# A change to a kernel

A Trainium2 kernel in raw Bass. Each change is traced through the code before it is run; then its result is given, and at the end why.

## The inputs

From the reference program:

~~~python
D_MODEL = 4096
BATCH = 1
SEQ = 256
DEPTH = 1
DEC_BATCH = 8
DEC_SEQ = 8
PAST_LEN = 2048
PAGE_SIZE = 128
W_A = D_MODEL // 4
W_B = D_MODEL // 2
W_C = D_MODEL // 4
MIX = W_A + W_B + W_C
CONV_A = 3
CONV_B = 4
LRU_HEADS = 16
LRU_HD = W_B // LRU_HEADS
LRU_C = 8.0
S5_GROUP = 16
S5_G = W_C // S5_GROUP
S5_P = 64
EPS = 1e-6
SPLITS = (W_A, W_A, W_A, W_A, W_B, W_B, W_C, W_C)
IN_COLS = 4 * W_A + 2 * W_B + 2 * W_C
kernel_name = "hybrid_conv_rglru_s5_decoder_step"
~~~

The reference program's inputs, by name, type and shape:

~~~text
x_prompt: float32 [1, 256, 4096]
x_sample: float32 [8, 8, 4096]
c_prompt: float32 [1, 4096]
c_sample: float32 [8, 4096]
state_conv_a: float32 [1, 8, 2, 1024]
state_conv_b: float32 [1, 8, 3, 2048]
state_lru_h: float32 [1, 8, 2048]
state_s5_re: float32 [1, 8, 64, 64]
state_s5_im: float32 [1, 8, 64, 64]
g_norm: float32 [1, 4096]
w_ada: float32 [1, 4096, 12288]
b_ada: float32 [1, 12288]
w_in: float32 [1, 4096, 10240]
w_conv_a: float32 [1, 3, 1024]
b_conv_a: float32 [1, 1024]
w_conv_b: float32 [1, 4, 2048]
b_conv_b: float32 [1, 2048]
w_rg: float32 [1, 16, 128, 128]
b_rg: float32 [1, 16, 128]
w_ig: float32 [1, 16, 128, 128]
b_ig: float32 [1, 16, 128]
lru_lambda: float32 [1, 2048]
s5_lambda_re: float32 [1, 64, 64]
s5_lambda_im: float32 [1, 64, 64]
s5_log_dt: float32 [1, 64]
s5_b_re: float32 [1, 64, 64, 16]
s5_b_im: float32 [1, 64, 64, 16]
s5_c_re: float32 [1, 64, 16, 64]
s5_c_im: float32 [1, 64, 16, 64]
s5_d: float32 [1, 64, 16]
w_glu: float32 [1, 1024, 1024]
b_glu: float32 [1, 1024]
w_out: float32 [1, 4096, 4096]
g_final: float32 [4096]
~~~

## The kernel

This version passes the check below. Parts that the changes do not touch are left out, as marked.

~~~python
from contextlib import ExitStack
import concourse.bass as bass
import numpy as np
from concourse import mybir
F32 = mybir.dt.float32
F32R = mybir.dt.float32r
ALU = mybir.AluOpType
ACT = mybir.ActivationFunctionType
P = 128
D = 4096
KT = D // P
TP, DB, DS = 256, 8, 8
T = TP + DB * DS
W_A, W_B, W_C = D // 4, D // 2, D // 4
S5_P, S5_I = 64, 16
EPS = 1e-6
COLS = 512
SLAB = 2 * COLS
BLK = COLS // P
# ... lines 20 to 34 stand in the diff
XW = PB - 3
C_BADA, C_G, C_WCA, C_BCA, C_WCB, C_BCB = 0, 96, 128, 152, 160, 224
# ... lines 37 to 48 left out
        self.sem, self.base, self.local = sem, 0, 0
# ... lines 50 to 55 left out
    def enter(self, i, per):
        self.start, self.per = self.now(), per
        self.base, self.local = self.start + i * per, 0
    def leave(self, n):
        assert self.local == self.per, (self.sem.name, self.local, self.per)
        self.base, self.local = self.start + n * self.per, 0
def build(nc, a):
    ctx = ExitStack()
    with ctx:
        def sem(name):
            return ctx.enter_context(nc.semaphore(name))
        ORIGIN, WORDS = 16512, 53208
        def at(name, off, *shape, dt=F32):
            n = int(np.prod(shape))
            assert off + n <= WORDS, name
            t = nc.alloc_sbuf_tensor_at(name, [P, *shape], dt, offset=ORIGIN + 4 * off)
            return t
# ... lines 73 to 78 left out
        NC_ = 8 * SW
        o_act = take(NC_ + 24 * T)
# ... lines 81 to 83 left out
        X = at("x", o_act, KT, T)
        ACTS = at("acts", o_act, NC_ + 24 * T)
        H_HI = at("h_hi", o_h, KT, T, dt=F32R)
        H_LO = at("h_lo", o_h + KT * T, KT, T, dt=F32R)
        RAW = at("w_raw", o_raw, RING, SLAB)
# ... lines 89 to 94 stand in the diff
        SEL, ONES = SELONES[:, 0:9], SELONES[:, 9:9 + P]
        o_s5h0 = take(512)
# ... lines 97 to 117 left out
        MASK = at("s5_mask", s + 2560, SW)
        STEP = at("s5_step", s + 2888, SW)
# ... lines 120 to 125 stand in the diff
        HRI = at("s5_h", s + 4200, 2, SW)
        o_b = o_act + NC_ + 8 * T
        o_s5 = o_b + NC_
        SG = at("silu_c", o_b, 8, SW)
# ... lines 130 to 138 left out
        Y_HI = at("y_hi", s, 8, SW, dt=F32R)
        Y_LO = at("y_lo", s + NC_, 8, SW, dt=F32R)
        ZG = at("z_glu", o_pad, BLK, SW)
        WG = at("w_gates", s, BLK, 2, P)
        PADB = at("pad_b", s + 1024, BLK, PB)
        SGB = at("silu_b", s + 1024, BLK, T)
        XB = at("xb", s + 2416, BLK, XW)
        R = at("lru_r", s + 3792, 2, XW)
        IG = at("lru_i", s + 4480, 2, XW)
        AA = at("lru_a", s + 5168, 2, XW)
        TH = at("lru_t", s + 5856, 2, XW)
# ... lines 150 to 155 left out
        CST = ACTS[:, 0:NC_].rearrange("p (n w) -> p n w", w=SW)
        CSTS = CST[:, :, TP:SW].rearrange("p n (s w) -> p n s w", w=DS + 1)
# ... lines 158 to 160 left out
        BROWS = BROW[:, :, TP:T].rearrange("p n (s w) -> p n s w", w=DS)
        SGS = SG[:, :, TP:SW].rearrange("p n (s w) -> p n s w", w=DS + 1)
        PADAS = PADA[:, :, 2 + TP:PA].rearrange("p n (s w) -> p n s w", w=DS + 2)
        PADBS = PADB[:, :, 3 + TP:PB].rearrange("p n (s w) -> p n s w", w=DS + 3)
        XS = X[:, :, TP:T].rearrange("p n (s w) -> p n s w", w=DS)
        HTS = HT[:, :, TP:T].rearrange("p n (s w) -> p n s w", w=DS)
# ... lines 167 to 176 stand in the diff
            sem, ["w_hi_done", "w_lo_done", "slab_done", "bank_done", "bank_free"])
        sq_done, sqa_done, sum_done, root_done, rstd_done = map(
# ... lines 179 to 191 stand in the diff
                  "hs_out", "lru_staged"])
        out_b, bg_done, convb_staged = sem("out_b"), sem("bg_done"), sem("convb_staged")
        mix_hi_done, mix_lo_done, x_back, gacc_done, gacc_out, gsel_done, gmod_done = map(
            sem, ["mix_hi_done", "mix_lo_done", "x_back", "gacc_done", "gacc_out", "gsel_done", "gmod_done"])
        y_done2, ysq_done, ysum_done, yroot, rstd2_done, fin_dve, fin_pool, out_y = map(
            sem, ["res_done", "ysq_done", "ysum_done", "yroot", "rstd2_done", "fin_dve", "fin_pool", "out_y"])
        ysq_used, lru_act, staged_a, c_done, fin_act = map(sem, ["ysq_used", "lru_act", "staged_a", "c_done", "fin_act"])
# ... lines 199 to 206 left out
        def _(sp):
            for one in from_one:
# ... lines 209 to 221 stand in the diff
            sp.wait_ge(bg_done, 4 + 1)
            sp.wait_ge(lru_staged, 8 + 1)
            sp.wait_ge(convb_staged, 4)
            for n in range(RING):
                sp.dma_start(ADA2[:, n], a["ada"][2 * ADA_J * SPG + n]).then_inc(gate_landed[n], 16)
            with sp.Fori(0, N_O * SPG // RING - 1) as r:
                for n in range(RING):
                    sp.wait_ge(w_lo_done, SLAB_O + r * RING + n + 1)
                    sp.dma_start(RAW[:, n], a["w"][SLAB_O + (r + 1) * RING + n]).then_inc(w_landed[n], 16)
                    sp.wait_ge(gate_used, r * RING + n + 1)
                    sp.dma_start(ADA2[:, n], a["ada"][2 * ADA_J * SPG + (r + 1) * RING + n]).then_inc(
                        gate_landed[n], 16)
            for g in range(FIN_DVE):
                sp.wait_ge(fin_dve, g + 1)
                sp.dma_start(a["y"][g], X[:, 4 * g:4 * g + 4]).then_inc(out_y, 16)
            for g in range(FIN_DVE, ADA_J):
# ... lines 238 to 264 stand in the diff
            pe.wait_ge(sqa_done, 8)
# ... lines 266 to 297 stand in the diff
                            pe.wait_ge(bbu_ready, u + 1)
                        pe.wait_ge(bu_used, 4 * u + j + 1)
                        r = slice(32 * j, 32 * j + 32)
                        mm(A0[0][:, 0:SW], BBU[r, 0, :], UU[r, :], start=True, stop=True)
                        mm(A0[1][:, 0:SW], BBU[r, 1, :], UU[r, :], start=True, stop=True).then_inc(bu_done, 1)
                    if c in (6, 9, 12, 15):
# ... lines 304 to 309 left out
                        mm(A0[2][r, 0:SW], CC[:, 0, j, :], HRI[:, 0, :], start=True, stop=False)
                        mm(A0[2][r, 0:SW], CC[:, 1, j, :], HRI[:, 1, :], start=False, stop=True).then_inc(y_done, 1)
# ... lines 312 to 323 stand in the diff
                            pe.wait_ge(xb_ready, 2 * i + pr + 1)
                            pe.wait_ge(gates_used, 2 * i + pr + 1)
                            for hd in range(2):
                                for w in range(2):
                                    last = mm(A0[2 * w + hd][:, 0:XW], WG[:, 2 * pr + hd, w, :],
                                              XB[:, 2 * pr + hd, :], start=True, stop=True)
                            last.then_inc(gates_done, 1)
            per = [2] * 4 + [1] * 8 + [0] * 4
            with pe.Fori(0, N_O) as j:
                n = 0
# ... lines 334 to 340 stand in the diff
                            k = 2 * n + kk
                            r = 32 * (k % 4)
                            last = mm(A0[0][r:r + 32, :], CT[:, k, :], ADA2[:, n % RING, kk, :], start=k < 4,
                                      stop=k >= KT - 4)
                        last.then_inc(gate_used, 1)
                        n += 1
                    if c == 13:
                        pe.wait_ge(gacc_out, j + 1)
                        pe.wait_ge(gmod_done, j + 1)
                        for b in range(BLK):
                            last = mm(A0[1][:, 9 * b:9 * b + 9], ACC2[:, b * P:(b + 1) * P], SEL, start=True,
# ... lines 352 to 356 left out
        def _(act):
# ... lines 358 to 362 left out
            def hi(nb, c, first=False):
                act.wait_ge(w_landed[c % RING], 4 * nb + 16 * (c // RING + 1))
                if not first:
                    act.wait_ge(slab_done, nb + c + 1 - RING + 1)
                fn(W_HI[:, c % RING], RAW[:, c % RING].rearrange("p (k n) -> p k n", k=2), ACT.Copy).then_inc(
                    w_hi_done, 1)
            def bank_ready(q, b, nb_next):
                if b < BLK - 1:
                    act.wait_ge(bank_done, 3 * q + b + 1)
                else:
                    act.wait_ge(slab_done, nb_next + 1)
# ... lines 374 to 393 left out
            fn(T0[2][:], T0[2][:], ACT.Exp).then_inc(s5_act, 1)
            act.wait_ge(s5_dve, 2)
            fn(T0[6][:], T0[6][:], ACT.Exp).then_inc(s5_act, 1)
            act.wait_ge(small_in, 16 * 7)
            act.wait_ge(s5_dve, 3)
            fn(NEG8SP[:], NEG8SP[:], ACT.Exp).then_inc(s5_act, 1)
# ... lines 400 to 434 stand in the diff
                then(fn(TCOS[par][:], TCOS[par][:], ACT.Square))
                fn(TCOS[par][:], TCOS[par][:], ACT.Copy, scale=-2.0, bias=1.0)
                fn(TSIN[par][:], TSIN[par][:], ACT.Sin, scale=TWO_PI).then_inc(table_done, 1)
            tables(0, 0)
            with act.Fori(0, 2) as h:
                st.enter(h, 32)
# ... lines 441 to 447 stand in the diff
                            act.wait_ge(bu_done, 4 * u + 1)
                            fn(UU[:], CST[:, u, :], ACT.Copy)
                            fn(BBU[:], BB[:, u], ACT.Copy).then_inc(bbu_ready, 1)
                        if c == 5:
                            act.wait_ge(cc_in, 16 * (u + 1))
                            fn(CC[:, 1], CC[:, 1], ACT.Copy, scale=-1.0).then_inc(cc_ready, 1)
# ... lines 454 to 485 left out
            for i in range(4):
                fn(Y_HI[:, 2 * i:2 * i + 2, :], CST[:, 2 * i:2 * i + 2, :], ACT.Copy).then_inc(y_hi_done, 1)
            for c in range(AHEAD, AHEAD + 2 * SPGG):
                hi(SLAB_G, c)
                if c in (6, 10):
                    g = (c - 6) // 4
                    for b in range(BLK):
                        if b == 0 and g == 0:
# ... lines 494 to 500 stand in the diff
            def rows_out(i, pr):
                act.wait_ge(hs_done, 2 * i + pr + 1)
                for hd in range(2):
                    n = 4 * i + 2 * pr + hd
                    fn(BROW[:, n, 0:TP], R[:, hd, 0:TP], ACT.Copy)
                    last = fn(BROWS[:, n], R[:, hd, TP:XW].rearrange("p (s w) -> p s w", w=DS + 3)[:, :, 3:], ACT.Copy)
# ... lines 507 to 515 stand in the diff
                            act.wait_ge(gates_done, 2 * i + pr + 1 + 1)
                            act.wait_ge(hs_out, 2 * i + pr + 1)
                            act.wait_ge(lru_staged, 2 * i + pr + 1)
                            for w, buf, col in ((0, R, C_BRG), (1, IG, C_BIG)):
                                for hd in range(2):
                                    last = fn(buf[:, hd, :], A0[2 * w + hd][:, 0:XW], ACT.Sigmoid,
# ... lines 522 to 524 left out
                            for hd in range(2):
                                n8 = NEG8SP[:, bass.ds(4 * i + 2 * pr + hd, 1)]
                                fn(AA[:, hd, :], R[:, hd, :], ACT.Exp, scale=n8)
                                last = fn(TH[:, hd, :], R[:, hd, :], ACT.Tanh, scale=n8)
                            last.then_inc(lru_act, 1)
                            act.wait_ge(lru_act, 4 * i + 2 * pr + 1)
                            fn(R[:], AA[:], ACT.Square).then_inc(lru_act, 1)
                        if g == 1 and c in (12, 17):
                            pr = c // 17
                            act.wait_ge(root_in, 2 * i + pr + 1)
# ... lines 535 to 552 stand in the diff
                if i == 4:
# ... lines 554 to 556 left out
                dst = H_HI[:, 4 * i:4 * i + 4, :]
# ... lines 558 to 564 left out
            def group_o(j, last_group):
                nb = SLAB_O + j * SPG
                for c in range(AHEAD, SPG if last_group else AHEAD + SPG):
                    hi(nb, c)
                    if c == 15:
                        act.wait_ge(gate_used, 16 * (j + 1))
                        fn(ACC2[:], A0[0][:], ACT.Copy).then_inc(gacc_out, 1)
# ... lines 572 to 578 stand in the diff
                    act.wait_ge(ysq_used, 4 * j + max(b - 1, 0) + 1)
                    fn(SQO[:, b % 2, :], X[:, 4 * j + b, :], ACT.Square).then_inc(ysq_done, 1)
            with act.Fori(0, N_O - 1) as j:
# ... lines 582 to 585 left out
            for g in range(FIN_DVE, ADA_J):
                for b in range(BLK):
                    k = 4 * g + b
                    act.wait_ge(fin_pool, k - 4 * FIN_DVE + 1)
                    last = fn(X[:, k, :], X[:, k, :], ACT.Copy, scale=PAR[:, C_GF + k:C_GF + k + 1])
                last.then_inc(fin_act, 1)
        @block.vector
        def _(dve):
            tt, ts, stt = nc.vector.tensor_tensor, nc.vector.tensor_scalar, nc.vector.scalar_tensor_tensor
            st = dve_step
            MUL, ADD, SUB = ALU.mult, ALU.add, ALU.subtract
# ... lines 597 to 599 left out
            def lo(nb, c):
                dve.wait_ge(w_hi_done, nb + c + 1)
                tt(W_LO[:, c % RING], RAW[:, c % RING].rearrange("p (k n) -> p k n", k=2),
                   W_HI[:, c % RING].bitcast(F32), SUB).then_inc(w_lo_done, 1)
# ... lines 604 to 672 left out
            then(tt(MAG[:, w], FI[:, w], B_RE[:, w], MUL))
# ... lines 674 to 681 stand in the diff
                dve.wait_ge(h_hi_done, j + 1)
# ... lines 683 to 688 stand in the diff
                for kk in range(BLK):
                    ts(HT[:, kk, 0:TP], HT[:, kk, 0:TP], MOD[:, 1, kk, 0:1], MOD[:, 0, kk, 0:1], MUL, ADD)
                then(tt(HTS[:], HTS[:], MOD[:, 1, :, 1:9].unsqueeze(3).to_broadcast([P, BLK, DB, DS]), MUL))
                tt(HTS[:], HTS[:], MOD[:, 0, :, 1:9].unsqueeze(3).to_broadcast([P, BLK, DB, DS]), ADD).then_inc(
                    ht_done, 1)
# ... lines 694 to 705 stand in the diff
                qr, qi = Q[par][:, 0, :], Q[par][:, 1, :]
                bu_re, bu_im = A0[0][:, 0:SW], A0[1][:, 0:SW]
# ... lines 708 to 716 left out
                then(nc.vector.tensor_copy(Q[par][:, :, TP:SW:DS + 1], S5H0[:, t, :, :]))
                dve.wait_ge(coef_done, t + 1)
                nc.vector.tensor_tensor_scan(qr, COEF[:], qr, 0.0, MUL, ADD)
# ... lines 720 to 726 stand in the diff
                then(ts(AROWS[:, n], PADAS[:, b, :, 0:DS], col(C_WCA + n), col(C_BCA + n), MUL, ADD))
                for k in (1, 2):
                    stt(AROW[:, n, 0:TP], PADA[:, b, k:k + TP], col(C_WCA + 8 * k + n), AROW[:, n, 0:TP], MUL, ADD)
# ... lines 730 to 736 left out
            with dve.Fori(0, 2) as h:
                st.enter(h, 16 * 4 + 4 * 4 - 1)
                dve.wait_ge(pada_ready, h + 1)
                for m in range(4):
                    u = 4 * h + m
                    nb = SLAB_A + u * SPG
                    for c in range(AHEAD, AHEAD + SPG):
# ... lines 744 to 746 left out
                        if m == 2 and c in (5, 8, 11, 14):
# ... lines 748 to 759 stand in the diff
                    stt(CST[:, u, :], CST[:, u, :], col(C_S5D + u), A0[2][:, 0:SW], MUL, ADD).then_inc(y_sum, 1)
            st.leave(2)
            for i in range(4):
                dve.wait_ge(y_hi_done, i + 1)
                tt(Y_LO[:, 2 * i:2 * i + 2, :], CST[:, 2 * i:2 * i + 2, :], Y_HI[:, 2 * i:2 * i + 2, :].bitcast(F32),
                   SUB).then_inc(y_lo_done, 1)
            for c in range(AHEAD, AHEAD + 2 * SPGG):
# ... lines 767 to 773 stand in the diff
            def conv_b(i, hd):
                n = 4 * i + hd
                ins = ts(XB[:, hd, :], PADB[:, hd, 0:XW], col(C_WCB + n), col(C_BCB + n), MUL, ADD)
# ... lines 777 to 780 left out
            def lru(i, pr):
# ... lines 782 to 787 left out
                for hd in range(2):
                    last = nc.vector.tensor_tensor_scan(R[:, hd, :], AA[:, hd, :], TH[:, hd, :], 0.0, MUL, ADD)
                last.then_inc(hs_done, 1)
# ... lines 791 to 804 stand in the diff
                            pr = c // 17
                            dve.wait_ge(lru_act, 4 * i + 2 * pr + 2)
# ... lines 807 to 815 stand in the diff
            for i in range(8):
                dve.wait_ge(mix_hi_done, i + 1)
                dst, hi_ = H_LO[:, 4 * i:4 * i + 4, :], H_HI[:, 4 * i:4 * i + 4, :].bitcast(F32)
# ... lines 819 to 826 left out
            def group_o(j, last_group):
                for c in range(AHEAD, SPG + (2 if last_group else AHEAD)):
                    if c < SPG or not last_group:
                        lo(SLAB_O + j * SPG, c)
                    if c == 16:
                        dve.wait_ge(gsel_done, j + 1)
                        tt(MOD[:, 2], A0[1][:, 0:36].rearrange("p (b n) -> p b n", n=9),
# ... lines 834 to 840 stand in the diff
                then(tt(OTS[:], OTS[:], MOD[:, 2, :, 1:9].unsqueeze(3).to_broadcast([P, BLK, DB, DS]), MUL))
                rows = XS[:, bass.ds(4 * j, BLK)]
                tt(rows, rows, OTS[:], ADD).then_inc(y_done2, 1)
# ... lines 844 to 861 left out
        def _(pool):
            tt, ts, copy = nc.gpsimd.tensor_tensor, nc.gpsimd.tensor_scalar, nc.gpsimd.tensor_copy
            st = pool_step
            MUL, ADD, SUB = ALU.mult, ALU.add, ALU.subtract
            def wait(sem_, value):
                pool.wait_ge(sem_, value)
                if not isinstance(value, int):
                    pool.sem_inc(pool_passed, 1)
# ... lines 870 to 875 left out
            def frac(t, par):
                sin, cos = TSIN[par][:], TCOS[par][:]
                then(copy(TURN[:], MAGF[:, 1, bass.ds(t, 1)]))
                then(ts(sin, STEP[:], TURN[:], 1.0, MUL, MUL))
# ... lines 880 to 888 stand in the diff
            with pool.Fori(0, 2) as h:
                st.enter(h, 4 * (4 * 8 - 1))
                wait(ag_done, h + 1)
                pad_a(h)
                for m in range(4):
# ... lines 894 to 918 left out
                    if m == 2:
                        wait(conva_done, h + 1)
                        copy(STG_A[:, :, :, 0], PADA[:, :, TP:PA:DS + 2])
                        copy(STG_A[:, :, :, 1], PADA[:, :, TP + 1:PA:DS + 2]).then_inc(staged_a, 1)
                        wait(staged_a, h + 1)
                        pool.dma_start(a["o_ca"][h], STG_A[:]).then_inc(out_a, 16)
                        wait(out_a, 16 * (h + 1))
            st.leave(2)
# ... lines 927 to 937 stand in the diff
                wait(convb_staged, i + 1)
                pool.dma_start(a["o_cb"][i], STG_B[:]).then_inc(out_b, 16)
                for pr in range(2):
                    wait(hs_done, 2 * i + pr + 1)
                    copy(STG_H[:, 2 * pr:2 * pr + 2, :], R[:, :, TP - 1:XW:DS + 3]).then_inc(lru_staged, 1)
                wait(lru_staged, 2 * i + 2 + 1)
# ... lines 944 to 960 left out
def slabs(w, starts, rows):
    out = []
    for s in starts:
        blk = np.stack([w[r:r + P, s:s + COLS] for r in rows])
        out.append(blk.reshape(len(rows) // 2, 2, P, COLS).transpose(0, 2, 1, 3).reshape(-1, P, SLAB))
    return np.concatenate(out)
# ... lines 967 to 972 left out
def kernel(**inputs):
# ... lines 974 to 976 left out
    f32 = np.float32
# ... lines 978 to 986 stand in the diff
    xT = channel_major(tok).transpose(0, 2, 1)
    cT = np.zeros((P, KT, 32), f32)
# ... lines 989 to 1006 left out
        by = v.reshape(8, 4, P)
# ... lines 1008 to 1045 left out
~~~

## The check

Each version is built for the chip and then run in the instruction-level simulator with its race detector on. The run must end, and the outputs must be finite and agree with the reference within bounds. A version can fail by a data race, a semaphore race, a deadlock, NaN or inf, wrong values, a read of memory that it has not written, or a refusal by the build. The simulator fills memory that was never written with NaN and refuses most reads of bytes that still belong to an earlier tile. The race detector takes semaphore waits and drains, with what follows from them, as order. Queue order serves between TensorE's matmuls and transposes, except in the row-tile case below; on another engine it does not order a compute instruction's write after an earlier compute instruction's read, whatever the distance. It also counts as data races, when nothing orders them, two engines on one PSUM bank and 32-partition quadrant, reads included; two matmuls from different row tiles of one tiling mode into one bank and quadrant; and two Pool instructions in which different Q7 cores both read or both write the same 16 partitions, the cores being counted from each operand's start partition. A wait on an engine's compute instruction covers its earlier compute instructions. Most reads of SBUF or PSUM bytes last written under another tensor's name are refused, padding included.

## Change 1, to the kernel above

~~~diff
--- before.py
+++ after.py
@@ -20,15 +20,23 @@
 SPG = KT // 2
 AHEAD = 3
 RING = 4
-N_U, N_A, N_G, N_B, N_O = 4, 8, 2, 8, 8
-SLAB_U = 0
-SLAB_A = SLAB_U + N_U * SPG
+SPH = SPG // 2
+SPGG = W_C // P // 2
+N_P, N_U, N_A, N_G, N_B, N_O = 8, 4, 8, 2, 8, 8
+SLAB_U = N_P * SPH
+SLAB_A = SLAB_U + N_U * SPH
 SLAB_G = SLAB_A + N_A * SPG
-SPGG = W_C // P // 2
 SLAB_B = SLAB_G + N_G * SPGG
-SLAB_O = SLAB_B + N_B * SPG
+SPB = SPH + SPG
+SLAB_O = SLAB_B + N_B // 2 * SPB
 SLABS = SLAB_O + N_O * SPG
+Q_U = N_P
+Q_A = Q_U + N_U
+Q_G = Q_A + N_A
+Q_B = Q_G + N_G
+Q_O = Q_B + N_B
 ADA_J = 8
+ADA_1 = ADA_J // 2
 SW = TP + DB * (DS + 1)
 PA = 2 + TP + DB * (DS + 2)
 PB = 3 + TP + DB * (DS + 3)
@@ -89,6 +97,7 @@
         W_HI = at("w_hi", o_w, RING, 2, COLS, dt=F32R)
         W_LO = at("w_lo", o_w + RING * SLAB, RING, 2, COLS, dt=F32R)
         ADA = at("ada_ring", o_w, 2 * RING, 2, COLS)
+        ADAX = at("ada_ring_x", o_act, RING, 2, COLS)
         CT = at("c_T", take(KT * 32), KT, 32)
         PAR = at("par", take(N_PAR), N_PAR)
         SELONES = at("sel_ones", take(9 + P), 9 + P)
@@ -120,6 +129,10 @@
         RSTD = at("rstd", s + 3216, T)
         HT = at("h_tmp", s + 3536, BLK, T)
         ACCS = at("ada_acc", s + 4816, COLS)
+        o_part = (WORDS - 4 * XW) // 8 * 8
+        assert o_part >= s + 4816 + COLS
+        PART_C = at("part_c", o_part, BLK, SW)
+        PART_B = at("part_b", o_part, BLK, XW)
         COEF = at("s5_coef", s + 3216, SW)
         TMPD = at("s5_tmpd", s + 3544, SW)
         TMPP = at("s5_tmpp", s + 3872, SW)
@@ -167,10 +180,16 @@
         OTS = OT[:, :, TP:T].rearrange("p n (s w) -> p n s w", w=DS)
         M = ctx.enter_context(nc.psum_tensor("m", [P, BLK, 512], F32))
         A0 = [ctx.enter_context(nc.psum_tensor(f"aux{i}", [P, 512], F32)) for i in range(4)]
+        PART_CS = PART_C[:, :, TP:SW].rearrange("p n (s w) -> p n s w", w=DS + 1)
+        PART_BS = PART_B[:, :, TP:XW].rearrange("p n (s w) -> p n s w", w=DS + 3)
         MS = M[:, :, TP:T].rearrange("p n (s w) -> p n s w", w=DS)
+        part_c, part_b = (nc.dram_tensor(k, (4, P, BLK, width), F32, kind="Internal").ap()
+                          for k, width in (("part_c", SW), ("part_b", XW)))
         small_in, x_in, s5_in = sem("small_in"), sem("x_in"), sem("s5_in")
         w_landed = [sem(f"w_landed{i}") for i in range(RING)]
         ada_landed = [sem(f"ada_landed{i}") for i in range(2 * RING)]
+        adax_landed = [sem(f"adax_landed{i}") for i in range(RING)]
+        part_free, part_out, part_c_in, part_b_in = map(sem, ["part_free", "part_out", "part_c_in", "part_b_in"])
         gate_landed = [sem(f"gate_landed{i}") for i in range(RING)]
         ada_used, gate_used = sem("ada_used"), sem("gate_used")
         w_hi_done, w_lo_done, slab_done, bank_done, bank_free = map(
@@ -179,13 +198,14 @@
             sem, ["sq_done", "sqa_done", "sum_done", "root_done", "rstd_done"])
         acc_done, acc_out, sel_done, ht_done, h_hi_done, h_lo_done = map(
             sem, ["acc_done", "acc_out", "sel_done", "ht_done", "h_hi_done", "h_lo_done"])
-        s5_act, s5_dve, bb_ready, strips_ready = map(sem, ["s5_act", "s5_dve", "bb_ready", "strips_ready"])
+        s5_act, s5_dve, bb_ready = map(sem, ["s5_act", "s5_dve", "bb_ready"])
         frac_done, table_done, coef_done, bbu_ready, cc_in, cc_ready = map(
             sem, ["frac_done", "table_done", "coef_done", "bbu_ready", "cc_in", "cc_ready"])
         bu_done, bu_used, q_done, hs5_done, y_done, y_sum, staged_s, out_s = map(
             sem, ["bu_done", "bu_used", "q_done", "hs5_done", "y_done", "y_sum", "staged_s", "out_s"])
         pada_ready, conva_done, ab_done, ag_done, out_a = map(
             sem, ["pada_ready", "conva_done", "ab_done", "ag_done", "out_a"])
+        silu_done = sem("silu_done")
         gelu_done, y_hi_done, y_lo_done, z_used = map(sem, ["gelu_done", "y_hi_done", "y_lo_done", "z_used"])
         wg_in, padb_ready, xb_ready, gates_done, gates_used, root_in, roots, hs_done, hs_out, lru_staged = map(
             sem, ["wg_in", "padb_ready", "xb_ready", "gates_done", "gates_used", "root_in", "roots", "hs_done",
@@ -209,13 +229,31 @@
                 sp.sem_inc(one, 1)
             for n in range(2 * RING):
                 sp.dma_start(ADA[:, n], a["ada"][n]).then_inc(ada_landed[n], 16)
-            with sp.Fori(1, 2 * ADA_J * SPG // (2 * RING)) as r:
+            with sp.Fori(1, 2 * ADA_1 * SPG // (2 * RING)) as r:
                 for n in range(2 * RING):
                     sp.wait_ge(ada_used, r * 2 * RING + n + 1 - 2 * RING)
                     sp.dma_start(ADA[:, n], a["ada"][r * 2 * RING + n]).then_inc(ada_landed[n], 16)
+            first = 2 * ADA_1 * SPG
             for n in range(RING):
                 sp.dma_start(RAW[:, n], a["w"][n]).then_inc(w_landed[n], 16)
-            with sp.Fori(1, SLAB_O // RING + 1) as r:
+            for n in range(RING):
+                if n == 0:
+                    sp.wait_ge(ht_done, 3 + 1)
+                if n == 3:
+                    sp.wait_ge(ht_done, 4 + 1)
+                sp.dma_start(ADAX[:, n], a["ada"][first + n]).then_inc(adax_landed[n], 16)
+            with sp.Fori(0, first // (2 * RING) - 1) as r:
+                for n in range(RING):
+                    for m in (2 * n, 2 * n + 1):
+                        sp.wait_ge(ada_used, first + r * 2 * RING + m + 1)
+                        sp.dma_start(ADAX[:, m % RING], a["ada"][first + RING + r * 2 * RING + m]).then_inc(
+                            adax_landed[m % RING], 16)
+                    sp.wait_ge(w_lo_done, r * RING + n + 1)
+                    sp.dma_start(RAW[:, n], a["w"][(r + 1) * RING + n]).then_inc(w_landed[n], 16)
+            for n in range(RING):
+                sp.wait_ge(ada_used, 2 * first - 2 * RING + n + 1)
+                sp.dma_start(ADAX[:, n], a["ada"][2 * first - RING + n]).then_inc(adax_landed[n], 16)
+            with sp.Fori(N_P * SPH // RING, SLAB_O // RING + 1) as r:
                 for n in range(RING):
                     sp.wait_ge(w_lo_done, r * RING + n + 1 - RING)
                     sp.dma_start(RAW[:, n], a["w"][r * RING + n]).then_inc(w_landed[n], 16)
@@ -238,27 +276,28 @@
                 sp.wait_ge(fin_act, g + 1 - FIN_DVE)
                 sp.dma_start(a["y"][g], X[:, 4 * g:4 * g + 4]).then_inc(out_y, 16)
             sp.wait_ge(out_y, 16 * ADA_J)
+            sp.wait_ge(part_out, 16 * N_P)
             sp.wait_ge(out_s, 16 * 8)
             sp.wait_ge(out_a, 16 * 2)
             sp.wait_ge(out_b, 32 * 4)
         @block.tensor
         def _(pe):
             mm = nc.tensor.matmul
-            def slab(nb, c, nk, q, hi, lo, width):
+            def slab(nb, c, nk, q, hi, lo, width, k0=0):
                 pe.wait_ge(w_lo_done, nb + c + 1)
                 s_ = c % RING
                 for b in range(BLK):
                     if c == 0:
                         pe.wait_ge(bank_free, 4 * q + b + 1)
                     for kk in range(2):
-                        k = 2 * c + kk
+                        k = k0 + 2 * c + kk
                         w_hi = W_HI[:, s_, kk, b * P:(b + 1) * P]
                         w_lo = W_LO[:, s_, kk, b * P:(b + 1) * P]
                         out = M[:, b, 0:width]
-                        mm(out, w_hi, hi[:, k, :], start=k == 0, stop=False)
+                        mm(out, w_hi, hi[:, k, :], start=k == k0, stop=False)
                         mm(out, w_hi, lo[:, k, :], start=False, stop=False)
-                        last = mm(out, w_lo, hi[:, k, :], start=False, stop=k == nk - 1)
-                    if k == nk - 1 and b < BLK - 1:
+                        last = mm(out, w_lo, hi[:, k, :], start=False, stop=k == k0 + nk - 1)
+                    if k == k0 + nk - 1 and b < BLK - 1:
                         last.then_inc(bank_done, 1)
                 last.then_inc(slab_done, 1)
             pe.wait_ge(small_in, 16 * 7)
@@ -266,32 +305,44 @@
             for i in range(4):
                 last = mm(A0[3][:, 0:T], ONES, SQA[:, i * T:(i + 1) * T], start=i == 0, stop=i == 3)
             last.then_inc(sum_done, 1)
-            with pe.Fori(0, ADA_J) as j:
+            def ada_slab(part, sl, slot):
+                for kk in range(2):
+                    k = 2 * sl + kk
+                    r = 32 * (k % 4)
+                    last = mm(A0[part][r:r + 32, :], CT[:, k, :], slot[:, kk, :], start=k < 4, stop=k >= KT - 4)
+                last.then_inc(ada_used, 1)
+            def ada_sum(j, part):
+                pe.wait_ge(acc_out, 2 * j + part + 1)
+                pe.wait_ge(ht_done, j + 1)
+                for b in range(BLK):
+                    last = mm(A0[2 + part][:, 9 * b:9 * b + 9], ACCS[:, b * P:(b + 1) * P], SEL, start=True, stop=True)
+                last.then_inc(sel_done, 1)
+            with pe.Fori(0, ADA_1) as j:
                 for part in range(2):
                     for sl in range(SPG):
                         pe.wait_ge(ada_landed[sl % 8], 64 * j + 32 * part + 16 * (sl // 8 + 1))
-                        for kk in range(2):
-                            k = 2 * sl + kk
-                            r = 32 * (k % 4)
-                            last = mm(A0[part][r:r + 32, :], CT[:, k, :], ADA[:, sl % 8, kk, :], start=k < 4,
-                                      stop=k >= KT - 4)
-                        last.then_inc(ada_used, 1)
-                    pe.wait_ge(acc_out, 2 * j + part + 1)
-                    pe.wait_ge(ht_done, j + 1)
+                        ada_slab(part, sl, ADA[:, sl % 8])
                     if part == 0:
                         pe.wait_ge(rstd_done, 1)
-                    for b in range(BLK):
-                        last = mm(A0[2 + part][:, 9 * b:9 * b + 9], ACCS[:, b * P:(b + 1) * P], SEL, start=True,
-                                  stop=True)
-                    last.then_inc(sel_done, 1)
+                    ada_sum(j, part)
+            with pe.Fori(0, ADA_J - ADA_1) as jj:
+                for part in range(2):
+                    for c in range(SPH):
+                        for sl in (2 * c, 2 * c + 1):
+                            pe.wait_ge(adax_landed[sl % RING], 128 * jj + 64 * part + 16 * (sl // RING + 1))
+                            ada_slab(part, sl, ADAX[:, sl % RING])
+                        if c % 2 == 0:
+                            pe.wait_ge(h_lo_done, c // 2 + 1 + 1)
+                        slab((2 * jj + part) * SPH, c, KT // 2, 2 * jj + part, H_HI, H_LO, T)
+                    ada_sum(jj + ADA_1, part)
             with pe.Fori(0, N_U) as g:
-                for c in range(SPG):
+                for c in range(SPH):
                     if c % 2 == 0:
-                        pe.wait_ge(h_lo_done, c // 2 + 1 + 1)
-                    slab(SLAB_U + g * SPG, c, KT, g, H_HI, H_LO, T)
+                        pe.wait_ge(h_lo_done, ADA_1 + c // 2 + 1 + 1)
+                    slab(SLAB_U + g * SPH, c, KT // 2, Q_U + g, H_HI, H_LO, T, k0=KT // 2)
             with pe.Fori(0, N_A) as u:
                 for c in range(SPG):
-                    slab(SLAB_A + u * SPG, c, KT, N_U + u, H_HI, H_LO, T)
+                    slab(SLAB_A + u * SPG, c, KT, Q_A + u, H_HI, H_LO, T)
                     if c in (0, 3, 6, 9):
                         j = c // 3
                         if j == 0:
@@ -312,12 +363,13 @@
             with pe.Fori(0, N_G) as g:
                 for c in range(SPGG):
                     pe.wait_ge(y_lo_done, c + 1)
-                    slab(SLAB_G + g * SPGG, c, 8, N_U + N_A + g, Y_HI, Y_LO, SW)
+                    slab(SLAB_G + g * SPGG, c, 8, Q_G + g, Y_HI, Y_LO, SW)
             with pe.Fori(0, N_B // 2) as i:
-                for g in range(2):
-                    for c in range(SPG):
-                        slab(SLAB_B + (2 * i + g) * SPG, c, KT, N_U + N_A + N_G + 2 * i + g, H_HI, H_LO, T)
-                        if g == 1 and c in (5, 11):
+                for c in range(SPH):
+                    slab(SLAB_B + i * SPB, c, KT // 2, Q_B + 2 * i, H_HI, H_LO, T, k0=KT // 2)
+                for c in range(SPG):
+                        slab(SLAB_B + i * SPB + SPH, c, KT, Q_B + 2 * i + 1, H_HI, H_LO, T)
+                        if c in (5, 11):
                             pr = c // 6
                             if pr == 0:
                                 pe.wait_ge(wg_in, 16 * (i + 1))
@@ -334,7 +386,7 @@
                 for c in range(SPG):
                     if c % 2 == 0:
                         pe.wait_ge(mix_lo_done, c // 2 + 1)
-                    slab(SLAB_O + j * SPG, c, KT, N_U + N_A + N_G + N_B + j, H_HI, H_LO, T)
+                    slab(SLAB_O + j * SPG, c, KT, Q_O + j, H_HI, H_LO, T)
                     for _ in range(per[c]):
                         pe.wait_ge(gate_landed[n % RING], 64 * j + 16 * (n // RING + 1))
                         for kk in range(2):
@@ -400,35 +452,44 @@
             act.wait_ge(s5_dve, 4)
             fn(T0[7][:], T0[5][:], ACT.Sin).then_inc(s5_act, 1)
             fn(T0[8][:], T0[5][:], ACT.Sin, scale=0.5).then_inc(s5_act, 1)
-            with act.Fori(0, ADA_J) as j:
-                for part in range(2):
-                    act.wait_ge(ada_used, 32 * j + 16 * (part + 1))
-                    act.wait_ge(sel_done, 2 * j + part + 1)
-                    fn(ACCS[:], A0[part][:], ACT.Copy).then_inc(acc_out, 1)
-                act.wait_ge(bb_ready, 1)
+            def acc_copy(j, part):
+                act.wait_ge(ada_used, 32 * j + 16 * (part + 1))
+                act.wait_ge(sel_done, 2 * j + part + 1)
+                fn(ACCS[:], A0[part][:], ACT.Copy).then_inc(acc_out, 1)
+            def h_hi(j):
                 act.wait_ge(ht_done, j + 1 + 1)
                 fn(H_HI[:, bass.ds(4 * j, 4), :], HT[:], ACT.Copy).then_inc(h_hi_done, 1)
-            act.wait_ge(ada_used, 2 * ADA_J * SPG)
+            with act.Fori(0, ADA_1 - 1) as j:
+                for part in range(2):
+                    acc_copy(j, part)
+                act.wait_ge(bb_ready, 1)
+                h_hi(j)
+            for part in range(2):
+                acc_copy(ADA_1 - 1, part)
+            act.wait_ge(ada_used, 2 * ADA_1 * SPG)
             for c in range(AHEAD):
                 hi(0, c, first=True)
-            with act.Fori(0, 2) as g:
-                nb = SLAB_U + g * SPG
-                for c in range(AHEAD, AHEAD + SPG):
-                    hi(nb, c)
-                for b in range(BLK):
-                    bank_ready(g, b, nb + SPG)
-                    if b == 0:
-                        act.wait_ge(strips_ready, 1)
-                    fn(CST[:, 4 * g + b, 0:TP], M[:, b, 0:TP], ACT.Copy)
-                    fn(CSTS[:, 4 * g + b, :, 1:], MS[:, b], ACT.Copy).then_inc(bank_free, 1)
-            with act.Fori(0, 2) as g:
-                nb = SLAB_U + (2 + g) * SPG
-                for c in range(AHEAD, AHEAD + SPG):
-                    hi(nb, c)
-                for b in range(BLK):
-                    bank_ready(2 + g, b, nb + SPG)
-                    fn(SG[:, 4 * g + b, 0:TP], M[:, b, 0:TP], ACT.Silu)
-                    fn(SGS[:, 4 * g + b, :, 1:], MS[:, b], ACT.Silu).then_inc(bank_free, 1)
+            h_hi(ADA_1 - 1)
+            for start, buf, samples in ((0, PART_C, PART_CS), (2, PART_B, PART_BS[:, :, :, 3:])):
+                off = 1 if start == 0 else 0
+                with act.Fori(start, start + 2) as jj:
+                    for part in range(2):
+                        n = 2 * jj + part
+                        for c in range(AHEAD, AHEAD + SPH):
+                            hi(n * SPH, c)
+                        acc_copy(jj + ADA_1, part)
+                        act.wait_ge(part_free, n + 1)
+                        for b in range(BLK):
+                            bank_ready(n, b, n * SPH + SPH)
+                            fn(buf[:, b, 0:TP], M[:, b, 0:TP], ACT.Copy)
+                            fn(samples[:, b, :, off:] if off else samples[:, b], MS[:, b], ACT.Copy).then_inc(
+                                bank_free, 1)
+                    h_hi(jj + ADA_1)
+            with act.Fori(0, N_U) as g:
+                for c in range(AHEAD, AHEAD + SPH):
+                    hi(SLAB_U + g * SPH, c)
+            act.wait_ge(bank_free, 4 * (Q_U + N_U) + 4)
+            fn(SG[:], SG[:], ACT.Silu).then_inc(silu_done, 1)
             def tables(par, tile):
                 act.wait_ge(frac_done, tile + 1)
                 then(fn(TCOS[par][:], TSIN[par][:], ACT.Sin, scale=TWO_PI / 2))
@@ -441,7 +502,7 @@
                 for m in range(4):
                     u = 4 * h + m
                     nb = SLAB_A + u * SPG
-                    q = N_U + u
+                    q = Q_A + u
                     for c in range(AHEAD, AHEAD + SPG):
                         hi(nb, c)
                         if c == 3:
@@ -494,7 +555,7 @@
                             act.wait_ge(ag_done, 2 + 1)
                         if b == 0 and g == 1:
                             act.wait_ge(z_used, 1)
-                        bank_ready(N_U + N_A + g, b, SLAB_G + 4 * (g + 1))
+                        bank_ready(Q_G + g, b, SLAB_G + 4 * (g + 1))
                         n = 4 * g + b
                         fn(ZG[:, b, :], M[:, b, 0:SW], ACT.Sigmoid, bias=PAR[:, C_BGLU + n:C_BGLU + n + 1]).then_inc(
                             bank_free, 1)
@@ -507,9 +568,9 @@
                 last.then_inc(hs_out, 1)
             with act.Fori(0, 4) as i:
                 for g in range(2):
-                    nb = SLAB_B + (2 * i + g) * SPG
-                    q = N_U + N_A + N_G + 2 * i + g
-                    for c in range(AHEAD, AHEAD + SPG):
+                    nb = SLAB_B + i * SPB + g * SPH
+                    q = Q_B + 2 * i + g
+                    for c in range(AHEAD, AHEAD + (SPG if g else SPH)):
                         hi(nb, c)
                         if g == 1 and c in (9, 15):
                             pr = c // 15
@@ -535,18 +596,12 @@
                             fn(TH[:], TH[:], ACT.Sqrt, scale=-1.0).then_inc(roots, 1)
                         if g == 1 and c == 14:
                             rows_out(i, 0)
-                    for b in range(BLK):
-                        if b == 0 and g == 0:
-                            act.wait_ge(padb_ready, i + 1)
-                        if b == 0 and g == 1:
-                            act.wait_ge(convb_staged, i + 1)
-                            act.wait_ge(xb_ready, 2 * i + 2)
-                        bank_ready(q, b, nb + SPG)
-                        if g == 0:
-                            fn(PADB[:, b, 3:3 + TP], M[:, b, 0:TP], ACT.Copy)
-                            fn(PADBS[:, b, :, 3:], MS[:, b], ACT.Copy).then_inc(bank_free, 1)
-                        else:
-                            fn(SGB[:, b, :], M[:, b, 0:T], ACT.Silu).then_inc(bank_free, 1)
+                for b in range(BLK):
+                    if b == 0:
+                        act.wait_ge(convb_staged, i + 1)
+                        act.wait_ge(xb_ready, 2 * i + 2)
+                    bank_ready(q, b, nb + SPG)
+                    fn(SGB[:, b, :], M[:, b, 0:T], ACT.Silu).then_inc(bank_free, 1)
                 rows_out(i, 1)
             act.wait_ge(slab_done, SLAB_O + 1)
             for i in range(8):
@@ -572,7 +627,7 @@
                 for b in range(BLK):
                     if b == 0:
                         act.wait_ge(y_done2, j + 1)
-                    bank_ready(N_U + N_A + N_G + N_B + j, b, nb + SPG)
+                    bank_ready(Q_O + j, b, nb + SPG)
                     fn(OT[:, b, :], M[:, b, 0:T], ACT.Copy).then_inc(bank_free, 1)
                 act.wait_ge(y_done2, j + 1 + 1)
                 for b in range(BLK):
@@ -674,8 +729,7 @@
             tt(BB[:, :, 1, :], by_unit(U3), by_unit(MAG), ADD).then_inc(bb_ready, 1)
             dve.wait_ge(bb_ready, 1)
             dve.wait_ge(rstd_done, 1)
-            with dve.Fori(0, ADA_J) as j:
-                st.enter(j, 3)
+            def h_tmp(j):
                 dve.wait_ge(h_lo_done, j + 1)
                 dve.wait_ge(sel_done, 2 * j + 1 + 1)
                 tt(MOD[:, 0], A0[2][:, 0:36].rearrange("p (b n) -> p b n", n=9), bias9(C_BADA + 4 * j), ADD)
@@ -683,6 +737,7 @@
                 for kk in range(BLK):
                     ins = stt(HT[:, kk, :], X[:, 4 * j + kk, :], col(C_G + 4 * j + kk), RSTD[:], MUL, MUL)
                 then(ins)
+            def h_rows(j):
                 dve.wait_ge(sel_done, 2 * j + 2 + 1)
                 then(stt(MOD[:, 1], A0[3][:, 0:36].rearrange("p (b n) -> p b n", n=9), 1.0,
                          bias9(C_BADA + 32 + 4 * j), ADD, ADD))
@@ -694,12 +749,40 @@
                 dve.wait_ge(h_hi_done, j + 1 + 1)
                 tt(H_LO[:, bass.ds(4 * j, BLK), :], HT[:], H_HI[:, bass.ds(4 * j, BLK), :].bitcast(F32),
                    SUB).then_inc(h_lo_done, 1)
-            st.leave(ADA_J)
+            with dve.Fori(0, ADA_1 - 1) as j:
+                st.enter(j, 3)
+                h_tmp(j)
+                h_rows(j)
+            st.leave(ADA_1 - 1)
+            h_tmp(ADA_1 - 1)
             for c in range(AHEAD):
                 lo(0, c)
-            with dve.Fori(0, N_U) as g:
-                for c in range(AHEAD, AHEAD + SPG):
-                    lo(SLAB_U + g * SPG, c)
+            h_rows(ADA_1 - 1)
+            with dve.Fori(0, ADA_J - ADA_1) as jj:
+                st.enter(jj, 3)
+                for c in range(AHEAD, AHEAD + 2 * SPH):
+                    lo(2 * jj * SPH, c)
+                    if c == AHEAD + SPH + 1:
+                        h_tmp(jj + ADA_1)
+                h_rows(jj + ADA_1)
+            st.leave(ADA_J - ADA_1)
+            def bank_ready(q, b, nb_next):
+                if b < BLK - 1:
+                    dve.wait_ge(bank_done, 3 * q + b + 1)
+                else:
+                    dve.wait_ge(slab_done, nb_next + 1)
+            for part, (strip, samples) in enumerate(((CST, CSTS), (SG, SGS))):
+                with dve.Fori(0, 2) as g:
+                    nb = SLAB_U + (2 * part + g) * SPH
+                    for c in range(AHEAD, AHEAD + SPH):
+                        lo(nb, c)
+                    for b in range(BLK):
+                        if b == 0:
+                            dve.wait_ge(part_c_in, 16 * (2 * part + g + 1))
+                        bank_ready(Q_U + 2 * part + g, b, nb + SPH)
+                        row, few = strip[:, 4 * g + b, 0:TP], samples[:, 4 * g + b, :, 1:]
+                        tt(row, row, M[:, b, 0:TP], ADD)
+                        tt(few, few, MS[:, b], ADD).then_inc(bank_free, 1)
             def freed(q, b):
                 return 4 * q + b + 1 + BLK
             def turn(t, par):
@@ -720,7 +803,7 @@
                 nc.vector.tensor_tensor_scan(qi, COEF[:], qi, 0.0, MUL, ADD).then_inc(q_done, 1)
             def conv_a(h, b):
                 n = 4 * h + b
-                dve.wait_ge(bank_free, freed(N_U + 4 * h + 1, b))
+                dve.wait_ge(bank_free, freed(Q_A + 4 * h + 1, b))
                 tt(PADA[:, b, 2:2 + TP], PADA[:, b, 2:2 + TP], AROW[:, n, 0:TP], MUL)
                 then(tt(PADAS[:, b, :, 2:], PADAS[:, b, :, 2:], AROWS[:, n], MUL))
                 ts(AROW[:, n, 0:TP], PADA[:, b, 0:TP], col(C_WCA + n), col(C_BCA + n), MUL, ADD)
@@ -748,12 +831,12 @@
                             conv_a(h, c // 3 - 1)
                         if m == 3 and c == 5:
                             dve.wait_ge(conva_done, h + 1)
-                            dve.wait_ge(bank_free, freed(N_U + 4 * h + 2, 3))
+                            dve.wait_ge(bank_free, freed(Q_A + 4 * h + 2, 3))
                             rows = AROW[:, bass.ds(4 * h, BLK), :]
                             tt(rows, rows, TMPA[:], MUL).then_inc(ab_done, 1)
                     if m == 3:
                         dve.wait_ge(ab_done, h + 1)
-                        dve.wait_ge(bank_free, freed(N_U + 4 * h + 3, 3))
+                        dve.wait_ge(bank_free, freed(Q_A + 4 * h + 3, 3))
                         rows = AROW[:, bass.ds(4 * h, BLK), :]
                         tt(rows, rows, TMPA[:], MUL).then_inc(ag_done, 1)
                     dve.wait_ge(y_done, 4 * u + 4 + 1)
@@ -767,7 +850,7 @@
                 lo(SLAB_G, c)
                 if c in (6, 10):
                     g = (c - 6) // 4
-                    dve.wait_ge(bank_free, freed(N_U + N_A + g, 3))
+                    dve.wait_ge(bank_free, freed(Q_G + g, 3))
                     tt(SG[:, 4 * g:4 * g + 4, :], SG[:, 4 * g:4 * g + 4, :], ZG[:], MUL).then_inc(z_used, 1)
             dve.wait_ge(z_used, 2)
             tt(CST[:], CST[:], SG[:], MUL).then_inc(c_done, 1)
@@ -791,14 +874,14 @@
             with dve.Fori(0, 4) as i:
                 st.enter(i, 3 * 4 + 2 + 2 * 3)
                 for g in range(2):
-                    nb = SLAB_B + (2 * i + g) * SPG
-                    for c in range(AHEAD, AHEAD + SPG):
+                    nb = SLAB_B + i * SPB + g * SPH
+                    for c in range(AHEAD, AHEAD + (SPG if g else SPH)):
                         lo(nb, c)
                         if g == 1 and c in (4, 8):
                             pr = c // 8
                             if pr == 0:
                                 dve.wait_ge(gates_done, 2 * i + 1)
-                                dve.wait_ge(bank_free, freed(N_U + N_A + N_G + 2 * i, 3))
+                                dve.wait_ge(bank_free, freed(Q_B + 2 * i, 3))
                             then(conv_b(i, 2 * pr))
                             conv_b(i, 2 * pr + 1).then_inc(xb_ready, 1)
                         if g == 1 and c in (11, 17):
@@ -807,9 +890,16 @@
                             stt(TH[:], R[:], 1.0, TH[:], ADD, MUL).then_inc(root_in, 1)
                         if g == 1 and c == 13:
                             lru(i, 0)
+                    if g == 0:
+                        dve.wait_ge(padb_ready, i + 1)
+                        for b in range(BLK):
+                            bank_ready(Q_B + 2 * i, b, nb + SPH)
+                            row, few = PADB[:, b, 3:3 + TP], PADBS[:, b, :, 3:]
+                            tt(row, row, M[:, b, 0:TP], ADD)
+                            tt(few, few, MS[:, b], ADD).then_inc(bank_free, 1)
                 lru(i, 1)
                 dve.wait_ge(hs_out, 2 * i + 2 + 1)
-                dve.wait_ge(bank_free, freed(N_U + N_A + N_G + 2 * i + 1, 3))
+                dve.wait_ge(bank_free, freed(Q_B + 2 * i + 1, 3))
                 rows = BROW[:, bass.ds(4 * i, BLK), :]
                 tt(rows, rows, SGB[:], MUL).then_inc(bg_done, 1)
             st.leave(4)
@@ -834,7 +924,7 @@
                            bias9(C_BADA + 64 + 4 * j), ADD).then_inc(gmod_done, 1)
                 dve.wait_ge(gmod_done, j + 1 + 1)
                 dve.wait_ge(x_back, 16 * 8)
-                dve.wait_ge(bank_free, freed(N_U + N_A + N_G + N_B + j, 3))
+                dve.wait_ge(bank_free, freed(Q_O + j, 3))
                 for b in range(BLK):
                     row = X[:, 4 * j + b, 0:TP]
                     stt(row, OT[:, b, 0:TP], MOD[:, 2, b, 0:1], row, MUL, ADD)
@@ -880,9 +970,18 @@
                 then(ts(cos, sin, 1.0, ROUND, MUL, ADD))
                 then(ts(cos, cos, 1.0, -ROUND, MUL, ADD))
                 tt(sin, sin, cos, SUB).then_inc(frac_done, 1)
+            for start, buf, dst in ((0, PART_C, part_c), (4, PART_B, part_b)):
+                with pool.Fori(0, 4) as n:
+                    nc.gpsimd.memset(buf[:], 0.0).then_inc(part_free, 1)
+                    wait(bank_free, 4 * n + 4 * start + 8)
+                    pool.dma_start(dst[n], buf[:]).then_inc(part_out, 16)
+                    wait(part_out, 16 * n + 16 * start + 16)
             wait(h_lo_done, ADA_J + 1)
-            nc.gpsimd.memset(CST[:, :, TP:SW:DS + 1], 0.0)
-            nc.gpsimd.memset(SG[:, :, TP:SW:DS + 1], 0.0).then_inc(strips_ready, 1)
+            wait(ada_used, 2 * ADA_J * SPG)
+            for g in range(4):
+                dst = CST if g < 2 else SG
+                pool.dma_start(dst[:, 4 * (g % 2):4 * (g % 2) + 4], part_c[g]).then_inc(part_c_in, 16)
+                wait(part_c_in, 16 * (g + 1))
             wait(bb_ready, 1)
             frac(0, 0)
             frac(1, 1)
@@ -927,11 +1026,13 @@
             wait(slab_done, SLAB_B + 1)
             with pool.Fori(0, 4) as i:
                 wait(bg_done, i + 1)
+                pool.dma_start(PADB[:, :, 3:PB], part_b[i]).then_inc(part_b_in, 16)
+                wait(part_b_in, 16 * (i + 1))
                 nc.gpsimd.memset(PADB[:, :, 0:3], 0.0)
                 copy(PADBS[:, :, :, 0:3], CBST[:, bass.ds(4 * i, BLK)]).then_inc(padb_ready, 1)
                 wait(gates_done, 2 * i + 1)
                 pool.dma_start(WG[:], a["wg"][i]).then_inc(wg_in, 16)
-                wait(bank_free, 4 * (N_U + N_A + N_G + 2 * i) + 8)
+                wait(bank_free, 4 * (Q_B + 2 * i) + 8)
                 copy(STG_B[:, :, :, 0], PADB[:, :, TP:PB:DS + 3])
                 copy(STG_B[:, :, :, 1], PADB[:, :, TP + 1:PB:DS + 3])
                 copy(STG_B[:, :, :, 2], PADB[:, :, TP + 2:PB:DS + 3]).then_inc(convb_staged, 1)
@@ -978,9 +1079,14 @@
     l = {k: v[0] for k, v in x.items() if v.shape[0] == 1 and k not in ("x_prompt", "c_prompt")}
     starts, rows = layouts()
     kt = [P * k for k in range(KT)]
+    lower, upper = kt[:KT // 2], kt[KT // 2:]
+    b_x, b_g = starts[12::2], starts[13::2]
     w = np.concatenate([
-        slabs(l["w_in"], starts[:12], kt), slabs(l["w_glu"], [0, COLS], kt[:8]), slabs(l["w_in"], starts[12:], kt),
+        slabs(l["w_in"], starts[:4] + b_x, lower), slabs(l["w_in"], starts[:4], upper),
+        slabs(l["w_in"], starts[4:12], kt), slabs(l["w_glu"], [0, COLS], kt[:8]),
+        *(part for i in range(4) for part in (slabs(l["w_in"], [b_x[i]], upper), slabs(l["w_in"], [b_g[i]], kt))),
         slabs(l["w_out"], [COLS * j for j in range(8)], rows)])
+    assert len(w) == SLABS
     order = [c for j in range(8) for c in (COLS * j, D + COLS * j)] + [2 * D + COLS * j for j in range(8)]
     ada = slabs(l["w_ada"], order, kt)
     tok = np.concatenate([x["x_prompt"][0], x["x_sample"].reshape(DB * DS, D)])
~~~

### Trace

1. Hunks in order.
   - Constants: `SPH`=8, `SPGG`=4, `SLAB_U`=64, `SLAB_A`=96, `SLAB_G`=224, `SLAB_B`=232, `SPB`=24, `SLAB_O`=328, `Q_*`, `ADA_1`=4.
   - SBUF: `ADAX` over `X`; `PART_C` and `PART_B` share `o_part`.
   - DRAM `part_c`, `part_b`; new semaphores; `strips_ready` goes and `silu_done` comes.
   - SP: 128 slabs of `ada` through `ADA`, the next 128 through `ADAX`, interleaved with `w`.
   - PE: `slab` gains `k0`; ada groups 4 to 7 interleave with eight lower-half slab groups; then U and B take upper halves.
   - ACT: half sums go to PART; Silu runs over `SG`; `PADB` evacuation is dropped.
   - DVE: `h_tmp`/`h_rows` split; DVE adds banks to `CST`, `SG`, `PADB`.
   - Pool: memset, store and reload of PART.
   - Host: slabs reordered.

2. Does `ADAX` overwrite live `X`? Four slots of 1024 words start at `o_act`; a tile of `X` has 320 words. Slots 0 to 2 end at word 3072, inside tile 9. `sp.wait_ge(ht_done, 3 + 1)`, with the initial one, means groups 0 to 2 (tiles 0 to 11) are read. Slot 3 ends at 4096, inside tile 12 of group 3, and waits for 5. Groups 4 to 7 start at word 5120, so they stay clear.

3. Slot reuse in `ADAX`. Trip r=0, m=0 loads item 4 into slot 0 after `ada_used` 129, the use of item 0. Trip r=14, m=7 loads item 123 after 248, item 119's use. The tail loads items 124 to 127 after 249 to 252, the uses of items 120 to 123. PE waits `128*jj + 64*part + 16*(sl//4+1)`: four loads per slot per part, so 64 agrees.

4. Weights: the interleaved loop loads `w[4..63]`, each after `lo` four slabs earlier; the next loop begins at r=16 and ends with slab 331, so the next slab is `SLAB_O`+4, as the later ring expects. Every `nb` (8n, 64+8g, 96+16u, 224, 232+24i+8g, 328+16j) is divisible by 4, so `4 * nb + 16 * (c // RING + 1)` counts right. `W_HI`/`W_LO` lie over `ADA`; ACT waits `ada_used` 128 first, and `lo` follows `w_hi_done`.

5. Can SP, PE, ACT and DVE form a cycle? In group n, ACT converts up to slab 8n+10 before `acc_copy`. That needs slab 8n+6 finished and `w[8n+10]`, which SP issues after the ada items of slab 8n+6 and `lo(8n+6)`. None needs the coming `acc_out`. PE reaches ada items 14 and 15 before slab 8n+7, then waits for `acc_out`, which ACT can give. DVE reaches `h_tmp` after `lo(16jj+12)`; the part 0 sum needs neither. `h_rows` follows `lo(16jj+18)`, which needs slab 16jj+14. `h_hi` follows the evacuation, and PE needs that `ht_done` only at the next group's first sum.
   At the last group, `w[64]` follows the tail loads, which need `ada_used` 252. PE gives that before slab 61, so `w[64]` can be loaded; ACT issues `hi(62)` and `hi(63)` before `hi(64..66)`, so `hi(64..66)` does not block slabs 62 and 63. At the start, `h_hi(3)` follows `hi(0..2)`, just as DVE puts `h_rows(3)` after `lo(0..2)`.

6. PSUM. ada accumulates into `A0[part]`; `ada_sum` waits `acc_out` before PE can return to that bank. `A0[2]` and `A0[3]` are rewritten only after `ht_done` j+1. ACT's copy is on one bank while PE writes the other. Slabs use `M`. `start=k == k0` begins each half afresh; the lower half has been copied out, since `bank_free` 4q+b+1 is awaited. `CT` matmuls use full rows at different column quadrants, so no row-tile conflict arises.

7. Who increments `bank_free`? DVE for the first four, then ACT for q 0 to 7, DVE for 8 to 11, ACT for A and G, DVE and ACT in turn for B, and ACT for O. Can increments mix? DVE's first for q=8 follows `bank_done` of q=8, given in the last slab, after PE awaited 36 = 4+32, all of ACT's. ACT waits 52 = 4+48 before Silu. In B, PE's wait at each c=0 gives the same chain. The counts cannot be met by another engine's increments.

8. PART. Pool memsets all bytes under the current name, raising `part_free` to n+1; ACT waits that. Pool waits `bank_free` 4n+8 (first four) or 4n+24, stores, and waits `part_out` before the next memset. Does the name change trouble a read? `PART_B` is wholly memset before it is stored. Size: 4·328=1312 and 4·344=1376 words from 51832 end at 53208, exactly `WORDS`. The first memset has no printed wait; whether an early scratch lies above `ACCS` stands in omitted lines, and the assertion covers only `ACCS`.

9. Reload into `CST` and `SG`, which lie over `X` and `ADAX`: Pool waits `h_lo_done` 9 and `ada_used` 256, so all readers are done. The ninth columns come back as the memset's zeros, replacing the deleted strips; Silu of zero is zero. DVE waits `part_c_in` per group. Each add has one PSUM input, legal on VectorE (the Trainium skill's PSUM page allows one). ACT's Silu and `UU` reads follow `bank_free` 52. `silu_done` has no printed waiter; DVE's read of `SG` waits a G-phase `bank_free` increment made later by ACT, which covers Silu.

10. `PADB` shares bytes with `SGB`. Pool's load waits `bg_done` i+1, the last `SGB` read, and for i=0 also `slab_done` `SLAB_B`+1, after `Y_HI` is read. Width PB-3 equals XW. The state columns are copied after `part_b_in`; DVE adds after `padb_ready`; staging waits `4 * (Q_B + 2 * i) + 8`. ACT's `SGB` write keeps both old waits and uses g=1's `nb` and `q`.

11. Values: host order is the four U groups' lower half, b_x lower, U upper, A, GLU, then b_x upper (8) and b_g (16) per i. That is 64+32+128+8+96+128=456, matching `SLABS` and PE's indices. `h_lo_done` 6 at U's c=0 means group 4 is done. The `then` count per group stays 3: one in `h_tmp`, two in `h_rows`.

12. One build question remains: SBUF and DRAM tensors both bear the names `part_c` and `part_b`; the printed lines do not say whether that is refused. The riskiest access is `ADAX` over `X`, closed by `sp.wait_ge(ht_done, 3 + 1)` and `sp.wait_ge(ht_done, 4 + 1)`. No printed line leaves a fault, so a pass is expected, with the unseen layout above `ACCS` as the main reserve.

Verdict before the run: it passes the check (chance of passing: 76 in 100).

### Result

The version passed the check.

## Why change 1 passed

A near version failed with a semaphore race:

~~~text
SemaphoreRace: DVE (I-9522) waits for semaphore $121 part_c_in >= 16, which can be met by Pool (I-8165) (incremented it to 16) and also by Pool (I-8168) (incremented it to 64): on hardware the wait may pass after either.
~~~

From that version to this one:

~~~diff
--- before.py
+++ after.py
@@ -982,4 +982,5 @@
                 dst = CST if g < 2 else SG
                 pool.dma_start(dst[:, 4 * (g % 2):4 * (g % 2) + 4], part_c[g]).then_inc(part_c_in, 16)
+                wait(part_c_in, 16 * (g + 1))
             wait(bb_ready, 1)
             frac(0, 0)
~~~

The near version broke in the four-load loop that refills `CST` and `SG` from `part_c`. All four loads increment one semaphore, `part_c_in`, and DVE waits at 16, 32, 48 and 64 before it adds into each block. `wait(part_c_in, 16 * (g + 1))` inside the loop holds Pool until load g has landed, so load g+1 is not yet issued and 16 can only mean the first load.

The near version lacks that line, so the four loads can be in flight together. Its message shows the result: DVE's wait at 16 can be met by I-8165, which brings the count to 16, and by I-8168, which brings it to 64. These are likely the first and the fourth load.

The rule is in the message and in the Trainium skill's DMA page, where a DMA's increments come from up to 16 engines that finish independently. When DMAs in flight share a semaphore, a threshold can pass before the earlier one has landed. In that case DVE could add into bytes of `CST` still to be overwritten (not run on a chip).

The `ADAX` ring avoids this with one semaphore per slot, and the `PADB` load with its own `wait(part_b_in, 16 * (i + 1))`.

The trace in hindsight. The forecast was right. Steps 2 to 7 close the ring, deadlock and `bank_free` risks, but step 9, which treats the reload, says "DVE waits `part_c_in` per group" and never asks whether one load alone can meet each threshold; the Pool wait between loads goes unmentioned.

One sentence of step 6 is false: "ACT's copy is on one bank while PE writes the other". `ada_sum` waits `acc_out` at 2j+part+1 before PE starts the next part, so during the copy PE works in `M` or waits.

Step 8 gives one end for both buffers: only `PART_B` ends at 53208, while the 1312 words of `PART_C` from 51832 end at 53144, so both still fit. Step 8 also rested on left-out lines for scratch above `ACCS`; step 12 left the shared names `part_c` and `part_b` open. The pass settles both for this build and simulator.

To carry over. When a change adds several DMAs that increment one semaphore and a consumer waits on intermediate multiples of 16 that do not take in all the DMAs that may be in flight by then, check that each load is issued only after the earlier one has landed or after the consumer's wait for the earlier one, or that each has its own semaphore.
